# A change to a kernel

A Trainium2 kernel in Tile for eight cores. Each change is traced through the code before it is run; then its result is given, and at the end why.

## The inputs

From the reference program:

~~~python
D_MODEL = 1024
BATCH = 1
SEQ = 1024
DEPTH = 2
GRID_W = 64
CTX_LEN = 256
N_MIXERS = 2
N_LRU_LAYERS = (DEPTH + 1) // 2
N_ATTN_LAYERS = DEPTH // 2
LRU_WIDTH = D_MODEL
LRU_BLOCKS = 8
LRU_BLOCK_W = LRU_WIDTH // LRU_BLOCKS
CONV_W = 4
LRU_C = 8.0
HEAD_DIM = 128
N_HEADS = D_MODEL // HEAD_DIM
N_KV_HEADS = 2
GROUP = N_HEADS // N_KV_HEADS
WINDOW = 128
QBLOCK = 128
QKV_WIDTH = (N_HEADS + 2 * N_KV_HEADS) * HEAD_DIM
ROPE_BASE = 10000.0
N_EXPERTS = 16
EXPERT_FF = 1024
CAPACITY_FACTOR = 2
NORM_EPS = 1e-6
NEG_INF = -1e30
kernel_name = "hybrid_rglru_swa_ecmoe_diffusion"
_drawn_inputs = setup_float32
def setup_float32(seed: int = 0) -> dict:
    key = jax.random.key(0)
    ks = jax.random.split(key, 24)
    f32 = jnp.float32
    nrm = lambda k, shape, s: jax.random.normal(k, shape, f32) * s
    u = jax.random.uniform(ks[12], (N_LRU_LAYERS, 2, LRU_WIDTH), f32, minval=0.9, maxval=0.999)
    p = u ** (1.0 / LRU_C)
    lru_lambda = jnp.log(p) - jnp.log1p(-p)
    return {
        "x": nrm(ks[0], (BATCH, SEQ, D_MODEL), 1.0),
        "c": nrm(ks[1], (BATCH, D_MODEL), 1.0),
        "ctx": nrm(ks[2], (BATCH, CTX_LEN, D_MODEL), 1.0),
        "c_ctx": nrm(ks[3], (D_MODEL,), 1.0),
        "ada_w": nrm(ks[4], (DEPTH, D_MODEL, 6 * D_MODEL), 0.5 * D_MODEL ** -0.5),
        "ada_b": nrm(ks[5], (DEPTH, 6 * D_MODEL), 0.02),
        "norm1_g": 1.0 + nrm(ks[6], (DEPTH, D_MODEL), 0.02),
        "norm2_g": 1.0 + nrm(ks[7], (DEPTH, D_MODEL), 0.02),
        "lru_w_in": nrm(ks[8], (N_LRU_LAYERS, D_MODEL, 2 * LRU_WIDTH), D_MODEL ** -0.5),
        "lru_conv_w": nrm(ks[9], (N_LRU_LAYERS, CONV_W, LRU_WIDTH), CONV_W ** -0.5),
        "lru_conv_b": nrm(ks[10], (N_LRU_LAYERS, LRU_WIDTH), 0.02),
        "lru_gate_w": nrm(ks[11], (N_LRU_LAYERS, 2, LRU_BLOCKS, LRU_BLOCK_W, 2 * LRU_BLOCK_W), LRU_BLOCK_W ** -0.5),
        "lru_gate_b": nrm(ks[13], (N_LRU_LAYERS, 2, LRU_BLOCKS, 2 * LRU_BLOCK_W), 0.02),
        "lru_lambda": lru_lambda,
        "lru_w_out": nrm(ks[14], (N_LRU_LAYERS, LRU_WIDTH, D_MODEL), LRU_WIDTH ** -0.5),
        "attn_w_qkv": nrm(ks[15], (N_ATTN_LAYERS, D_MODEL, QKV_WIDTH), D_MODEL ** -0.5),
        "attn_sink": nrm(ks[16], (N_ATTN_LAYERS, N_HEADS), 0.5),
        "attn_w_o": nrm(ks[17], (N_ATTN_LAYERS, N_HEADS * HEAD_DIM, D_MODEL), (N_HEADS * HEAD_DIM) ** -0.5),
        "moe_router": nrm(ks[18], (DEPTH, D_MODEL, N_EXPERTS), D_MODEL ** -0.5),
        "moe_w_gate": nrm(ks[19], (DEPTH, N_EXPERTS, D_MODEL, EXPERT_FF), D_MODEL ** -0.5),
        "moe_w_up": nrm(ks[20], (DEPTH, N_EXPERTS, D_MODEL, EXPERT_FF), D_MODEL ** -0.5),
        "moe_w_down": nrm(ks[21], (DEPTH, N_EXPERTS, EXPERT_FF, D_MODEL), EXPERT_FF ** -0.5),
        "final_g": 1.0 + nrm(ks[22], (D_MODEL,), 0.02),
    }
def setup_float32(seed=0):
    import zlib
    import numpy as np
    out = dict(_drawn_inputs(seed))
    spreads = {}
    factors = {'norm1_g': 4.123, 'norm2_g': 7.689, 'lru_gate_b': 8.0, 'attn_sink': 8.0, 'final_g': 2.856}
    for name, (base, spread) in spreads.items():
        noise = np.random.default_rng([zlib.crc32(name.encode()), seed]).standard_normal(out[name].shape)
        drawn = base * np.exp(spread * noise) if base else spread * noise
        out[name] = __import__('jax').numpy.asarray(drawn.astype(out[name].dtype))
    for name, factor in factors.items():
        out[name] = (out[name] * factor).astype(out[name].dtype)
    return out
def setup_inputs():
    return {k: jnp.asarray(v).astype(jnp.bfloat16) for k, v in setup_float32(0).items()}
~~~

## The kernel

This version passes the check below. Parts that the changes do not touch are left out, as marked.

~~~python
import numpy as np
import ml_dtypes
from contextlib import ExitStack
from concourse import mybir
import concourse.bass as bass
BF = mybir.dt.bfloat16
FH = mybir.dt.float16
F32 = mybir.dt.float32
I32 = mybir.dt.int32
ALU = mybir.AluOpType
AF = mybir.ActivationFunctionType
AX = mybir.AxisListType
E8 = ("core_a", "core_b", "hbm")
GROUPS = [list(range(8))]
EPS = 1e-6
NA = 3
def input_shard_spec():
    return {
        "moe_w_gate": (None, E8, None, None),
        "moe_w_up": (None, E8, None, None),
        "moe_w_down": (None, E8, None, None),
        "lru_conv_w": (None, None, E8),
        "lru_conv_b": (None, E8),
        "lru_gate_w": (None, None, E8, None, None),
        "lru_gate_b": (None, None, E8, None),
        "lru_lambda": (None, None, E8),
    }
# ... lines 28 to 62 left out
def kernel(tc, ins, outs):
    nc = tc.nc
    V, S, T, Gp, SY = nc.vector, nc.scalar, nc.tensor, nc.gpsimd, nc.sync
    cst_np, cs_np, mask_np, sel_np, tk_np, cfh_np, id_np = _tables()
    cfh_d = nc.inline_tensor(cfh_np, name="cfh_tab")
# ... lines 68 to 76 left out
    SYNC = mybir.DependencyInfo(mybir.DependencyClass.Sync, mybir.DependencyReason.DATA)
    def after(later, earlier):
        tc.add_manual_dep(later.ins, earlier.ins.name, SYNC, reason="load order")
    def xchg(dst, src, repeat=None, rearrange=None):
        with tc.collective(replica_groups=GROUPS, shared_outs=[dst], sems=1) as cc:
            inc = cc.remote_dma_broadcast_einops(dst, src, remote_sem=cc.sems[0], repeat=repeat, rearrange=rearrange)
            cc.wait_inc(cc.sems[0], inc, acquire=[dst])
    def gather8(dst, src):
        xchg(dst, src, repeat="R p f -> S p R f")
    def a2a(dst, src):
        xchg(dst, src, rearrange="R p S f -> S p R f")
    es = ExitStack()
    cp = es.enter_context(tc.sbuf_pool(name="const", bufs=1))
    wp = es.enter_context(tc.sbuf_pool(name="wring", bufs=8))
    sp = es.enter_context(tc.sbuf_pool(name="small", bufs=3))
    ps = es.enter_context(tc.psum_pool(name="ps", bufs=4))
    ps2 = es.enter_context(tc.psum_pool(name="psw", bufs=2))
    def bank(dt=F32):
        return ps.tile([128, 512], F32, name="a") if dt == F32 else ps.tile([128, 1024], dt, name="at", tag="a")
    def bank2():
        return ps2.tile([128, 1024], F32, name="b")
    neghalf = cp.tile([128, 32], F32, name="neghalf")
    Gp.memset(neghalf[:], -0.5)
    def rstd_of(ms, n, np_=128):
        v = sp.tile([128, n], F32, name=f"rv{n}")
        V.tensor_scalar(v[0:np_], ms, 1.0 / 1024, EPS, op0=ALU.mult, op1=ALU.add)
        r = sp.tile([128, n], F32, name=f"rr{n}")
        Gp.tensor_tensor(r[0:np_], v[0:np_], neghalf[0:np_, 0:n], op=ALU.pow)
        return r
    man = tc.manual_schedule(engines={mybir.EngineType.PE, mybir.EngineType.Activation, mybir.EngineType.DVE, mybir.EngineType.Pool})
    man.__enter__()
    ident_t = cp.tile([128, 128], BF, name="ident")
    ident = ident_t[:]
    SY.dma_start(out=ident, in_=id_d[:, :])
    warm = cp.tile([128, 2], F32, name="warm")
    V.memset(warm[:], 0.0)
    S.activation(warm[:, 0:1], warm[:, 1:2], AF.Tanh)
    rows = cp.tile([36, 128], BF, name="rows")
# ... lines 115 to 119 left out
    rowsB = cp.tile([9, 128], BF, name="rowsB")
    rows2 = cp.tile([26, 128], BF, name="rows2")
    cst = cp.tile([128, 130], F32, name="cst")
    lp_stack = ExitStack()
    lp = lp_stack.enter_context(tc.sbuf_pool(name="lru", bufs=1))
    gt_ = lp_stack.enter_context(tc.sbuf_pool(name="lrut", bufs=2))
    slot = lambda: wp.tile([128, 4096], BF, name="w")
    sl0, sl1, sl2, sl3, sl4, sl5, sl6, sl7 = [slot() for _ in range(8)]
    kf8 = lambda v, f: v.rearrange("p (k f) -> p k f", f=f)
    def ada_load(t, l, off, width):
        SY.dma_start(out=t, in_=ins["ada_w"][l, :, bass.ds(pid * width + off, width)].rearrange("(k p) f -> p k f", p=128))
        return t
# ... lines 132 to 137 left out
    gwt = lp.tile([128, 2, 256], BF, name="gw")
    gw = gwt[:]
    for n_, i2 in enumerate((4, 0, 1, 2, 3)):
        if n_ == 1:
            SY.dma_start(out=w_in[:, :, 1, :], in_=ins["lru_w_in"][0, :, bass.ds(pid * 128 + 1024, 128)].rearrange("(k p) f -> p k f", p=128))
            late.append(SY.dma_start(out=rowsB[0:4, :], in_=ins["lru_conv_w"][0]))
            late.append(SY.dma_start(out=rowsB[4:5, :], in_=ins["lru_conv_b"][:, :]))
            late.append(SY.dma_start(out=rowsB[5:9, :], in_=ins["lru_gate_b"][0].rearrange("d o (g p) -> (d o g) p", p=128)))
        if n_ == 3:
            late.append(SY.dma_start(out=cst[:], in_=cst_d[:, :]))
        xk[i2] = kf8(xslot[i2], 1024)
        xld = SY.dma_start(out=xk[i2], in_=(xsrc[0][:, 2 * i2:2 * i2 + 2, :] if i2 < 4 else xsrc[1]))
        if n_:
            late.append(xld)
    SY.dma_start(out=gw, in_=ins["lru_gate_w"][0, :, 0].rearrange("d i j -> i d j"))
    SY.dma_start(out=w_in[:, :, 0, :], in_=ins["lru_w_in"][0, :, bass.ds(pid * 128, 128)].rearrange("(k p) f -> p k f", p=128))
# ... lines 154 to 163 left out
    sel = cp.tile([48, 2, 128], BF, name="sel")
    SY.dma_start(out=sel[:].rearrange("p e m -> p (e m)"), in_=sel_d[bass.ds(pid, 1), :, :].rearrange("o k m -> (o k) m"))
    tk = cp.tile([128, 2], I32, name="tk")
    SY.dma_start(out=tk[:], in_=tk_d[bass.ds(pid, 1), :, :].rearrange("o k m -> (o k) m"))
    chf = cp.tile([128, 640], FH, name="chf")
    SY.dma_start(out=chf[:], in_=cfh_d[:, :])
    csn = cp.tile([128, 256], F32, name="csn")
    SY.dma_start(out=csn[:], in_=cs_d[bass.ds(pid, 1), :, :].rearrange("o k m -> (o k) m"))
    msk = cp.tile([128, 640], BF, name="msk")
    SY.dma_start(out=msk[:], in_=mask_d[bass.ds(pid, 1), :, :].rearrange("o k m -> (o k) m"))
    snk_r = cp.tile([128, 8], BF, name="snk_r")
    SY.dma_start(out=snk_r[:], in_=ins["attn_sink"][:, :].to_broadcast([128, 8]))
    rbs = []
    for l in range(2):
        rb = cp.tile([128, 8, 16], BF, name=f"rb{l}")
# ... lines 179 to 181 left out
    def wload(src, h):
        t = wp.tile([128, 8, 512], BF, name="w")
        v = src.rearrange("(k p) f -> p k f", p=128)[:, :, h * 512:(h + 1) * 512]
        for q in range(2):
            loads.append(SY.dma_start(out=t[:, 4 * q:4 * q + 4, :], in_=v[:, 4 * q:4 * q + 4, :]))
        return t
    def wload2(src):
        return [wload(src, 0), wload(src, 1)]
    identf = cst[:, 0:128]
    onesf = cst[:, 128:129]
    onesb_t = cp.tile([128, 128], BF, name="onesb")
    onesb = onesb_t[:]
    V.memset(onesb, 1.0)
    uhl = [[lp.tile([128, 1027], FH, name=f"ul{q}") for q in range(2)], [lp.tile([128, 259], FH, name=f"uc{q}") for q in range(2)]]
# ... lines 196 to 199 left out
    def colsof(r, n, name):
        pt = bank(BF)
        T.transpose(pt[:, 0:n], r[:], ident[0:n, 0:n])
        c_ = cp.tile([128, n], F32, name=name)
        V.tensor_copy(c_[:], pt[:, 0:n])
        return c_
# ... lines 206 to 208 left out
    sth = cp.tile([128, 16], F32, name="sth")
    S.activation(sth[:], col[:, 0:16], AF.Tanh, scale=0.5)
    sf = cp.tile([128, 16], F32, name="sf")
    V.scalar_tensor_tensor(sf[:], sth[:], 1.0, col[:, 0:16], op0=ALU.add, op1=ALU.mult)
    sfv = sf[:].rearrange("p (s k) -> p k s", s=2)
    sT = cp.tile([128, 8, 4], FH, name="sT")
# ... lines 215 to 217 left out
    kc = cp.tile([128, 2], F32, name="kc")
    labs = sp.tile([128, 2], F32, name="labs")
    V.scalar_tensor_tensor(labs[:], lam, -1.0, lam, op0=ALU.mult, op1=ALU.min)
    le = sp.tile([128, 2], F32, name="le")
    S.activation(le[:], labs[:], AF.Exp)
    ll = sp.tile([128, 2], F32, name="ll")
    S.activation(ll[:], le[:], AF.Ln, bias=1.0)
    S.activation(warm[:, 0:1], warm[:, 1:2], AF.Tanh)
    lm = sp.tile([128, 2], F32, name="lm")
    V.tensor_scalar(lm[:], lam, 0.0, 4.0, op0=ALU.min, op1=ALU.mult)
    def ada_pe(w, nb, pt, o=0):
        for b in range(nb):
            for k in range(8):
                T.matmul(pt[:, 4 * (o + b):4 * (o + b) + 4], w[:, k, b * 128:(b + 1) * 128], sT[:, k, :], start=k == 0, stop=k == 7)
        return (pt[:, 4 * o:4 * (o + nb)].rearrange("p (b s) -> p b s", s=4),)
    def ada_ev(dst, pv, nb, bias):
        V.tensor_tensor(dst, pv[:, :, 0:2], bias.unsqueeze(2).to_broadcast([128, nb, 2]), op=ALU.add)
        return V.tensor_tensor(dst, dst, pv[:, :, 2:4], op=ALU.add)
    adA = cp.tile([128, 2, 2], F32, name="adA")
# ... lines 237 to 239 left out
    modA0 = cp.tile([128, 8, 4], F32, name="modA0")
# ... lines 241 to 243 left out
    av = [lp.tile([128, 1280], F32, name=f"av{d}") for d in range(2)]
    bv = [lp.tile([128, 1280], F32, name=f"bv{d}") for d in range(2)]
    hv = [lp.tile([128, 1280], F32, name=f"hv{d}") for d in range(2)]
    rsx = cp.tile([128, 10], F32, name="rsx")
    s1 = cp.tile([128, 8, 2], F32, name="s1")
    sh1h = cp.tile([128, 8, 4], FH, name="sh1h")
    ws1 = lp.tile([128, 4096], FH, name="ws1")
    ws = [t[:].bitcast(FH).rearrange("p (q s k f) -> p q s k f", q=2, s=2, k=8) for t in (sl7, ws1)]
    ub = cp.tile([128, 2, 2], F32, name="ub")
    xT = lp.tile([128, 8, 1280], BF, name="xT")
    rbc = lp.tile([128, 1280], F32, name="rbc")
    yv = lp.tile([128, 1280], F32, name="yv")
    xb = lp.tile([128, 1280], F32, name="xb")
    xbh = lp.tile([128, 1280], FH, name="xbh")
    xbl = lp.tile([128, 1280], FH, name="xbl")
    dg = lp.tile([128, 4, 128], BF, name="dg")
    hgb = cp.tile([128, 4], F32, name="hgb")
    CH = [(1024, 256, 1), (0, 512, 0), (512, 512, 0)]
    xtp = [None] * 10
    def x_T(i2):
        pt = ps2.tile([128, 2048], BF, name="bx", tag="b")
        for i in (0, 1):
            for k in range(8):
                T.transpose(pt[:, i * 1024 + k * 128:i * 1024 + (k + 1) * 128], xk[i2][:, i, k * 128:(k + 1) * 128], ident)
            xtp[2 * i2 + i] = pt[:, i * 1024:(i + 1) * 1024].rearrange("p (k t) -> p k t", k=8)
    def evac(i, e):
        if e is S:
            S.activation(xT[:, :, i * 128:(i + 1) * 128], xtp[i], AF.Copy)
        else:
            V.tensor_copy(xT[:, :, i * 128:(i + 1) * 128], xtp[i])
    def stat(i, e):
        xi = xk[i // 2][:, i % 2, :]
        jk = av[0 if e is S else 1][:].bitcast(BF)[:, 0:1024]
        if e is S:
            S.activation(jk, xi, AF.Square, accum_out=rsx[:, i:i + 1])
        else:
            V.scalar_tensor_tensor(jk, xi, 1.0, xi, op0=ALU.mult, op1=ALU.mult, accum_out=rsx[:, i:i + 1])
    def row_rstd(i0, n):
        return i0, n, rstd_of(rsx[:, i0:i0 + n], n)
    def row_bc(i0, n, r):
        pt = bank()
        for i in range(n):
            T.matmul(pt[:, i * 128:(i + 1) * 128], r[:, i:i + 1].to_broadcast([128, 128]), identf, start=True, stop=True)
        S.activation(rbc[:, i0 * 128:(i0 + n) * 128], pt[:, 0:n * 128], AF.Copy)
    tv = lambda tmp: tmp[:, 0:1024].rearrange("p (k f) -> p k f", k=8)
    def ws_tmp(hf, s, e, tmp):
        e.tensor_tensor(tv(tmp), w_in[:, :, hf, :], s1[:, :, s:s + 1].to_broadcast([128, 8, 128]), op=ALU.mult)
    def ws_hi(hf, s, tmp):
        S.activation(ws[hf][:, 0, s], tv(tmp), AF.Copy)
    def ws_lo(hf, s, e, tmp):
        e.tensor_tensor(ws[hf][:, 1, s], tv(tmp), ws[hf][:, 0, s], op=ALU.subtract)
    def mk_ub(hf):
        pt = bank()
        for k in range(8):
            T.matmul(pt[:, 0:4], w_in[:, k, hf, :], sh1h[:, k, :], start=k == 0, stop=k == 7)
        V.tensor_copy(ub[:, hf, :], pt[:, 0:2])
        V.tensor_tensor(ub[:, hf, :], ub[:, hf, :], pt[:, 2:4], op=ALU.add)
    def u_mm(ci, hf):
        o, n, s = CH[ci]
        pt = bank() if hf else bank2()
        for q in range(2):
            for k in range(8):
                T.matmul(pt[:, 0:n], ws[hf][:, q, s, k, :], xT[:, k, o:o + n], start=k == 0 and q == 0, stop=k == 7 and q == 1)
        return pt
    def u_ev(ci, pt):
        o, n, s = CH[ci]
        t = hv[0][:, o:o + n]
        V.tensor_tensor(t, pt[:, 0:n], rbc[:, o:o + n], op=ALU.mult)
        oo = 0 if s else o
        hi, lo = uhl[s][0][:, 1 + oo:1 + oo + n], uhl[s][1][:, 1 + oo:1 + oo + n]
        S.activation(hi, t, AF.Identity, bias=ub[:, 1, s:s + 1])
        V.scalar_tensor_tensor(lo, t, ub[:, 1, s:s + 1], hi, op0=ALU.add, op1=ALU.subtract)
    def conv(ci):
        o, n, s = CH[ci]
        pt = bank()
        oo = 0 if s else o
        for q in range(2):
            for k in range(4):
                T.matmul(pt[:, 0:n], dg[:, k, :], uhl[s][q][:, oo + k:oo + k + n], start=k == 0 and q == 0, stop=k == 3 and q == 1)
        S.activation(xbh[:, o:o + n], pt[:, 0:n], AF.Identity, bias=colB[:, 4:5])
        V.tensor_scalar(xb[:, o:o + n], pt[:, 0:n], colB[:, 4:5], None, op0=ALU.add)
        V.tensor_tensor(xbl[:, o:o + n], xb[:, o:o + n], xbh[:, o:o + n], op=ALU.subtract)
    gst = {}
    def gate_a(ci, d):
        o, n, s = CH[ci]
        pr, pi = bank(), bank()
        for g_, pp in ((0, pr), (1, pi)):
            T.matmul(pp[:, 0:n], gw[:, d, g_ * 128:(g_ + 1) * 128], xbh[:, o:o + n], start=True, stop=False)
            T.matmul(pp[:, 0:n], gw[:, d, g_ * 128:(g_ + 1) * 128], xbl[:, o:o + n], start=False, stop=True)
        thr = gt_.tile([128, 512], F32, name="thr")
        S.activation(thr[:, 0:n], pr[:, 0:n], AF.Tanh, scale=0.5, bias=hgb[:, 2 * d:2 * d + 1])
        a_ = av[d][:, o:o + n]
        S.activation(a_, thr[:, 0:n], AF.Exp, scale=kc[:, d:d + 1], bias=kc[:, d:d + 1])
        a2 = gt_.tile([128, 512], F32, name="a2")
        Gp.tensor_tensor(a2[:, 0:n], a_, a_, op=ALU.mult)
        tl = gt_.tile([128, 512], F32, name="tl")
        S.activation(tl[:, 0:n], thr[:, 0:n], AF.Tanh, scale=kc[:, d:d + 1], bias=kc[:, d:d + 1])
        thi = gt_.tile([128, 512], F32, name="thi")
        S.activation(thi[:, 0:n], pi[:, 0:n], AF.Tanh, scale=0.5, bias=hgb[:, 2 * d + 1:2 * d + 2])
        gst[ci, d] = a2, tl, thi
    def gate_b(ci, d):
        o, n, s = CH[ci]
        a2, tl, thi = gst[ci, d]
        V.scalar_tensor_tensor(hv[d][:, o:o + n], thi[:, 0:n], 1.0, xb[:, o:o + n], op0=ALU.add, op1=ALU.mult)
        V.scalar_tensor_tensor(bv[d][:, o:o + n], a2[:, 0:n], 1.0, tl[:, 0:n], op0=ALU.add, op1=ALU.mult)
    def y_ev(ci, pt):
        o, n, s = CH[ci]
        V.tensor_tensor(yv[:, o:o + n], pt[:, 0:n], rbc[:, o:o + n], op=ALU.mult)
    def sqrt_(ci, d):
        o, n, s = CH[ci]
        S.activation(bv[d][:, o:o + n], bv[d][:, o:o + n], AF.Sqrt, scale=-0.25)
    def scan(ci, d):
        o, n, s = CH[ci]
        sl = slice(o, o + n)
        V.tensor_tensor(bv[d][:, sl], bv[d][:, sl], hv[d][:, sl], op=ALU.mult)
        if d == 0:
            ini = 0.0 if s else (hv[0][:, 1279:1280] if o == 0 else hv[0][:, o - 1:o])
            V.tensor_tensor_scan(hv[0][:, sl], av[0][:, sl], bv[0][:, sl], ini, op0=ALU.mult, op1=ALU.add)
        else:
            ini = 0.0 if s else hv[1][:, o + n:o + n + 1]
            r_ = lambda t: t[:, sl][:, ::-1]
            V.tensor_tensor_scan(r_(hv[1]), r_(av[1]), r_(bv[1]), ini, op0=ALU.mult, op1=ALU.add)
    identh, swaph, onesh, itD, itA = (chf[:, 128 * i:128 * (i + 1)] for i in range(5))
    rbf = [cp.tile([128, 8, 16], F32, name=f"rbf{l}") for l in range(2)]
    xcur = cp.tile([128, 1024], F32, name="xcur")
    xcT = cp.tile([128, 8, 32], F32, name="xcT")
    cols = {}
    def prep_cols():
        mR = modR[:].rearrange("p r (b s) -> p r b s", s=2)
        for nm, boff, nb, first in (("sc2_0", 0, 4, 16), ("sh2_0", 0, 4, 8), ("g1_0", 0, 4, 0), ("g2_0", 0, 4, 24), ("sh1_1", 4, 2, 0),
                                    ("sc1_1", 4, 2, 8), ("g1_1", 6, 4, 0), ("sh2_1", 6, 4, 8), ("sc2_1", 6, 4, 16), ("g2_1", 6, 4, 24)):
            t = cp.tile([128, 8, 2], F32, name=nm)
            r0 = first // nb
            Gp.tensor_copy(t[:].rearrange("p (r b) s -> p r b s", b=nb), mR[:, r0:r0 + 8 // nb, boff:boff + nb, :])
            cols[nm] = t
    def scal(name, sc, g):
        t = cp.tile([128, 8, 2], F32, name=name)
        V.scalar_tensor_tensor(t[:], cols[sc][:], 1.0, g.unsqueeze(2).to_broadcast([128, 8, 2]), op0=ALU.add, op1=ALU.mult)
        return t
    def bc_parts(name, parts):
        gcol = cols[name][:, :, 0]
        hi = cp.tile([128, 8], FH, name="bhi_" + name)
        V.tensor_copy(hi[:], gcol)
        src = [hi]
        if parts == 2:
            lo = cp.tile([128, 8], FH, name="blo_" + name)
            V.tensor_tensor(lo[:], gcol, hi[:], op=ALU.subtract)
            src.append(lo)
        return src
    def bcast(name, src):
        pt = bank2()
        for k in range(8):
            for q, sq_ in enumerate(src):
                T.matmul(pt[:, k * 128:(k + 1) * 128], sq_[:, k:k + 1].to_broadcast([128, 128]), identh, start=q == 0, stop=q == len(src) - 1)
        t = cp.tile([128, 1024], F32 if len(src) == 2 else FH, name="bc_" + name)
        S.activation(t[:], pt[:], AF.Copy)
        return t
    def rconst(l, s):
        pt = bank()
        for k in range(8):
            T.matmul(pt[0:16, 16:17], rbf[l][:, k, :], cols[f"sh2_{l}"][:, k, s:s + 1], start=k == 0, stop=k == 7)
        r16 = sp.tile([16, 1], F32, name="r16")
        V.tensor_copy(r16[:], pt[0:16, 16:17])
        return r16
    def rconst_bc(r16, name):
        pt = bank()
        T.matmul(pt[:, 0:16], r16[:].to_broadcast([16, 128]), identf[0:16, 0:16], start=True, stop=True)
        c_ = cp.tile([128, 16], F32, name=name)
        V.tensor_copy(c_[:], pt[:, 0:16])
        return c_
    def rscale(l, s):
        t = cp.tile([128, 8, 16], F32, name=f"rs{l}{s}")
        Gp.tensor_tensor(t[:], rbf[l][:], s2[l][:, :, s:s + 1].to_broadcast([128, 8, 16]), op=ALU.mult)
        return t
    x_T(4)
    stat(8, S)
    stat(9, S)
    V.scalar_tensor_tensor(s1[:], A0[:, 8:16, :], 1.0, n1c(0).unsqueeze(2).to_broadcast([128, 8, 2]), op0=ALU.add, op1=ALU.mult)
    V.tensor_copy(sh1h[:, :, 0:2], A0[:, 0:8, :])
    V.tensor_tensor(sh1h[:, :, 2:4], A0[:, 0:8, :], sh1h[:, :, 0:2], op=ALU.subtract)
    ws_tmp(1, 1, V, bv[0])
    ws_hi(1, 1, bv[0])
    evac(8, V)
    evac(9, V)
    colB = colsof(rowsB, 9, "colB")
    for k in range(4):
        Gp.tensor_scalar(dg[:, k, :], ident, colB[:, k:k + 1], None, op0=ALU.mult)
    V.tensor_scalar(hgb[:], colB[:, 5:9], 0.5, None, op0=ALU.mult)
    mk_ub(1)
    rr = row_rstd(8, 2)
    ws_lo(1, 1, V, bv[0])
    ws_tmp(1, 0, V, bv[1])
    x_T(0)
    ux0 = u_mm(0, 1)
    evac(0, V)
    stat(0, S)
    ws_hi(1, 0, bv[1])
    evac(1, V)
    x_T(1)
    ws_lo(1, 0, V, bv[1])
    evac(2, V)
    evac(3, V)
    x_T(2)
    stat(1, S)
    stat(2, S)
    stat(3, S)
    row_bc(*rr)
    rr = row_rstd(0, 4)
    evac(4, V)
    evac(5, V)
    x_T(3)
    stat(4, S)
    stat(5, S)
    row_bc(*rr)
    stat(6, S)
    stat(7, S)
    u_ev(0, ux0)
    ux1 = u_mm(1, 1)
    evac(6, V)
    evac(7, V)
    rr = row_rstd(4, 4)
    ws_tmp(0, 1, Gp, bv[0])
    row_bc(*rr)
    conv(0)
    u_ev(1, ux1)
    ux2 = u_mm(2, 1)
    ws_tmp(0, 0, Gp, bv[1])
    gate_a(0, 0)
    gate_a(0, 1)
    ws_hi(0, 1, bv[0])
    ws_lo(0, 1, Gp, bv[0])
    u_ev(2, ux2)
    ws_hi(0, 0, bv[1])
    ws_lo(0, 0, Gp, bv[1])
    col2 = colsof(rows2, 26, "col2")
    mk_ub(0)
    adR = cp.tile([128, 10, 2], F32, name="adR")
    pta = bank()
    ada_todo = [ada_pe(w, nb, pta, o) + (o, nb) for (w, o, nb) in ((awB0, 0, 4), (awA1, 4, 2), (awB1, 6, 4))]
    conv(1)
    conv(2)
    gate_b(0, 0)
    gate_b(0, 1)
    for pv, o, nb in ada_todo:
        ada_ev(adR[:, o:o + nb, :], pv, nb, col2[:, o:o + nb])
    for l in range(2):
        Gp.tensor_copy(rbf[l][:], rbs[l][:])
    Gp.tensor_copy(xcur[:], xo_b)
    modR = cp.tile([128, 8, 20], F32, name="modR")
    gather8(modR[:], adR[:].rearrange("p b s -> p (b s)"))
    gate_a(1, 0)
    gate_a(2, 1)
    prep_cols()
    y0 = u_mm(0, 0)
    gate_b(1, 0)
    gate_b(2, 1)
    y_ev(0, y0)
    sqrt_(0, 0)
    sqrt_(0, 1)
    sqrt_(1, 0)
    sqrt_(2, 1)
    gate_a(2, 0)
    y2 = u_mm(2, 0)
    s2 = [scal(f"s2_{l}", f"sc2_{l}", n2c(l)) for l in range(2)]
    s1b = scal("s1b", "sc1_1", n1c(1))
    bsrc = [(nm, bc_parts(nm, 2 if nm == "g1_0" else 1)) for nm in ("g1_0", "g2_0", "g1_1", "g2_1")]
    scan(0, 0)
    scan(0, 1)
    scan(1, 0)
    gate_a(1, 1)
    y1 = u_mm(1, 0)
    scan(2, 1)
    gate_b(2, 0)
    y_ev(2, y2)
    gate_b(1, 1)
    rsc = [[rscale(0, 0), rscale(0, 1)], [rscale(1, 0)]]
    sqrt_(2, 0)
# ... lines 521 to 525 left out
    bcs = {nm: bcast(nm, src) for nm, src in bsrc[:2]}
    ptx = bank(BF)
    for k in range(8):
        T.transpose(ptx[:, k * 32:(k + 1) * 32], xc_b[:, k * 128:(k + 1) * 128], ident[0:32, 0:32])
    scan(2, 0)
    scan(1, 1)
    z = cp.tile([128, 8, 320], FH, name="z")
    zz = []
    for ci, n0 in ((0, 0), (2, 4), (1, 0)):
        o, n, s = CH[ci]
        t0, t1 = hv[0][:, o:o + n], hv[1][:, o:o + n]
        (V if ci == 1 else Gp).tensor_tensor(t0, t0, t1, op=ALU.add)
        V.tensor_tensor(t1, t0, yv[:, o:o + n], op=ALU.mult)
        if s:
            zz.append((t1.rearrange("p (r t) -> p r t", r=8), z[:, :, 256:288], z[:, :, 288:320]))
        else:
            zz.append((t1.rearrange("p (r t) -> p r t", r=4), z[:, n0:n0 + 4, 0:128], z[:, n0:n0 + 4, 128:256]))
        S.activation(zz[-1][1], zz[-1][0], AF.Copy)
        if len(zz) > 1:
            V.tensor_tensor(zz[-2][2], zz[-2][0], zz[-2][1], op=ALU.subtract)
    V.tensor_tensor(zz[-1][2], zz[-1][0], zz[-1][1], op=ALU.subtract)
    zr = cp.tile([128, 8, 320], FH, name="zr")
    S.activation(warm[:, 0:1], warm[:, 1:2], AF.Exp)
# ... lines 549 to 554 left out
    snk = cp.tile([128, 8], F32, name="snk")
    V.tensor_copy(snk[:], snk_r[:])
    w_out = wload2(ins["lru_w_out"][0])
    def addgate(src, bc, h, n=512):
        sl = slice(h * n, (h + 1) * n)
        t = mt.tile([128, 512], F32, name="gt")
        V.tensor_tensor(t[:, 0:n], src, bc[:, sl], op=ALU.mult)
        V.tensor_tensor(xcur[:, sl], t[:, 0:n], xcur[:, sl], op=ALU.add)
    def ctx_add(src, g):
        t = mt.tile([128, 8, 32], F32, name="ct", bufs=1)
        V.tensor_tensor(t[:], src, g.to_broadcast([128, 8, 32]), op=ALU.mult)
        V.tensor_tensor(xcT[:], t[:], xcT[:], op=ALU.add)
    def half_stats(h, ms, n=512):
        jk = mt.tile([128, 512], BF, name="jk2")
        S.activation(jk[:, 0:n], xcur[:, h * n:(h + 1) * n], AF.Square, accum_out=ms[:, h:h + 1])
    def rstd2(ms):
        t = sp.tile([128, 1], F32, name="mssum")
        V.reduce_sum(t[:], ms[:], axis=AX.X)
        return rstd_of(t[:], 1)
    def experts_early(l):
        we = {}
        for e, h in ((0, 0), (0, 1), (1, 0)):
            we["g", e, h] = wload(ins["moe_w_gate"][l, e], h)
            we["u", e, h] = wload(ins["moe_w_up"][l, e], h)
        return we
    def experts_late(l, we, gate):
        n = len(loads)
        we["g", 1, 1] = wload(ins["moe_w_gate"][l, 1], 1)
        we["u", 1, 1] = wload(ins["moe_w_up"][l, 1], 1)
        for h in range(2):
            for e in range(2):
                we["d", e, h] = wload(ins["moe_w_down"][l, e], h)
        for ld in loads[n:]:
            after(ld, gate)
    we0 = experts_early(0)
    def moe(l, we, proj_w, proj_lhs, proj_bc, ctx_norm):
        has_ctx = l == 0
        W = 160 if has_ctx else 128
        sh2 = cols[f"sh2_{l}"]
        bg2 = bcs[f"g2_{l}"]
        JA = 8 - NA
        XN = mp.tile([128, 8, 1024], FH, name="XN")
        R = mp.tile([128, 2, 1024], F32, name="R")
        xf = mp.tile([128, 1024], F32, name="xf", tag="Pw2")
        xg = mp.tile([128, 8, 2, W], FH, name=f"xg{l}")
        ms = sp.tile([128, 2], F32, name="msl")
        def lat_mm(h):
            pt = bank()
            for k in range(8):
                ls = proj_lhs(k)
                for q, l_ in enumerate(ls):
                    T.matmul(pt[:], l_, proj_w[h][:, k, :], start=k == 0 and q == 0, stop=k == 7 and q == len(ls) - 1)
            return pt
        def key_exp(np_, lp_, rstd, rc):
            lg = sp.tile([128, 16], F32, name="lg")
            V.scalar_tensor_tensor(lg[0:np_], lp_, rstd, rc, op0=ALU.mult, op1=ALU.add)
            mx = sp.tile([128, 1], F32, name="mx")
            V.reduce_max(mx[0:np_], lg[0:np_], axis=AX.X, negate=True)
            ex = sp.tile([128, 16], F32, name="ex")
            sm = sp.tile([128, 1], F32, name="sm")
            S.activation(ex[0:np_], lg[0:np_], AF.Exp, bias=mx[0:np_], accum_out=sm[0:np_])
            return ex, sm
        def key_make(np_, ex, sm, tkc, dst):
            V.reciprocal(sm[0:np_], sm[0:np_])
            ky = sp.tile([128, 16], F32, name="ky")
            V.tensor_scalar(ky[0:np_], ex[0:np_], sm[0:np_], 1e-30, op0=ALU.mult, op1=ALU.add)
            ki = sp.tile([128, 16], I32, name="ki")
            V.tensor_scalar(ki[0:np_], ky[0:np_].bitcast(I32), -1024, tkc, op0=ALU.bitwise_and, op1=ALU.bitwise_or)
            k3 = sp.tile([128, 48], BF, name="k3")
            kf_ = ki[0:np_].bitcast(F32)
            rem = sp.tile([128, 16], F32, name="krem")
# ... lines 626 to 638 left out
        if has_ctx:
            ptv = pcx[:, 0:512].rearrange("p (m t) -> p m t", m=8)
            cth = mt.tile([128, 8, 32], F32, name="cth", bufs=1)
# ... lines 642 to 644 left out
            sq = mt.tile([128, 8, 32], F32, name="sq", tag="ct", bufs=1)
# ... lines 646 to 654 left out
        if has_ctx:
            rsC = rstd_of(cps[0:32, 0:1], 1, 32)
            exC = key_exp(32, cps[0:32, 16:32], rsC[0:32], rcb[l][1][0:32])
            KCs = mp.tile([48, 32], BF, name="KCs")
# ... lines 659 to 679 left out
        if has_ctx:
            KTc = mp.tile([48, 8, 32], BF, name="KTc")
            gather8(KTc[:], KCs[:])
        exL = key_exp(128, lps[:, 0:16], rs[:], rcb[l][0][:])
        KTs = mp.tile([48, 128], BF, name="KTs")
        key_make(128, *exL, tk[:, 0:1], KTs[:])
        KT = mp.tile([48, 8, 128], BF, name="KT")
        gather8(KT[:], KTs[:])
        xn = mt.tile([128, 1024], FH, name="xn2", bufs=1)
        V.tensor_scalar(xn[:], xcur[:], rs[:], None, op0=ALU.mult)
        gather8(XN[:], xn[:])
        if has_ctx:
            xnc = mt.tile([32, 1024], FH, name="xnc", bufs=1)
            S.activation(xnc[:], xcp[0:32, :], AF.Copy, scale=rsC[0:32])
            XC = mp.tile([32, 8, 1024], FH, name="XC", tag="part")
# ... lines 695 to 702 left out
            kcc = mp.tile([128, 4], F32, name="kcc")
            V.tensor_copy(kcc[:], kp2[:, 0:4])
            Rc = mp.tile([128, 512], F32, name="Rc")
            S.activation(Rc[:], rpc[:], AF.Copy)
            Ccs = []
            for e in range(2):
                for j in range(2):
                    C = mt.tile([128, 256], BF, name="Cc", bufs=4)
                    V.tensor_scalar(C[:], Rc[:, e * 256:(e + 1) * 256], kcc[:, 2 * j + e:2 * j + e + 1], None, op0=ALU.is_lt)
                    Ccs.append(C)
        kcol = mp.tile([128, 16], F32, name="kcol")
# ... lines 714 to 716 left out
        Gm = mp.tile([128, 8, 2, 128], FH, name="Gm")
        Pw = mp.tile([128, 2, 1024], FH, name="Pw", tag="Pw2")
        JO = (0, 7, 1, 2, 6, 3, 4, 5)
        st = {}
        def keys_bc(e):
            rp = bank2()
            for h in range(2):
                T.matmul(rp[:, h * 512:(h + 1) * 512], sel[:, e, :], KT[:, 4 * h:4 * h + 4, :], start=True, stop=True)
            if e == 0:
                V.tensor_copy(kcol[:], kcp[:, 0:16])
                V.tensor_copy(R[:, e, 0:512], rp[:, 0:512])
            else:
                S.activation(R[:, e, 0:512], rp[:, 0:512], AF.Copy)
            S.activation(R[:, e, 512:1024], rp[:, 512:1024], AF.Copy)
            return rp
        def compare(e, rp):
            Cs = [None] * 8
            for j in JO:
                C = mt.tile([128, 1024], BF, name="C", bufs=8)
                Cs[j] = C
                kk = kcol[:, 2 * j + e:2 * j + e + 1]
                if j < JA:
                    V.tensor_scalar(C[:], R[:, e, :], kk, 2.0, op0=ALU.is_lt, op1=ALU.mult)
                else:
                    S.activation(C[:], rp[:], AF.Sign, scale=-1.0, bias=kk)
            st[e] = Cs
        def rank_mm(e):
            rkp = bank()
            for i in range(8):
                for jj, j in enumerate(JO):
                    T.matmul(rkp[:, i:i + 1], st[e][j][:, i * 128:(i + 1) * 128], onesb[:, 0:1], start=jj == 0, stop=jj == 7)
            rk = sp.tile([128, 8], F32, name="rk")
            V.tensor_copy(rk[:], rkp[:, 0:8])
            for i in range(8):
                V.tensor_scalar(Gm[:, i, e, :], itD if i < JA else itA, rk[:, i:i + 1], None, op0=ALU.is_equal)
# ... lines 752 to 766 left out
        def scatter_mat(e):
            gp_ = bank(FH)
            for j in range(8):
                T.transpose(gp_[:, j * 128:(j + 1) * 128], Gm[:, j, e, :], identh)
            V.tensor_tensor(Pw[:, e, :], gp_[:], R[:, e, :], op=ALU.mult)
        hT = [mp.tile([128, 8, W], FH, name=f"hT{l}{e}") for e in range(2)]
        def gate_up(e, f0):
            pg, pu = bank(), bank()
            for pp, nm in ((pg, "g"), (pu, "u")):
                w = we[nm, e, f0 // 4]
                for f in range(2):
                    fc = (f0 + f) % 4
                    for k in range(8):
                        T.matmul(pp[:, f * W:(f + 1) * W], w[:, k, fc * 128:(fc + 1) * 128], xg[:, k, e, :], start=k == 0, stop=k == 7)
            sg = mt.tile([128, 2 * W], FH, name=f"sg{l}")
            S.activation(sg[:], pg[:, 0:2 * W], AF.Silu)
            V.scalar_tensor_tensor(hT[e][:, f0:f0 + 2, :].rearrange("p f c -> p (f c)"), sg[:], 0.0625, pu[:, 0:2 * W], op0=ALU.mult, op1=ALU.mult)
# ... lines 784 to 787 left out
        if has_ctx:
            Pc = mp.tile([128, 2, 256], FH, name="Pc")
            Gc = mp.tile([32, 8, 2, 32], FH, name="Gc")
# ... lines 791 to 794 left out
            Pct = mt.tile([128, 512], FH, name="Pct", bufs=1)
# ... lines 796 to 807 left out
            xcm = mt.tile([128, 8, 64], F32, name="xcm", tag="xnc", bufs=1)
# ... lines 809 to 824 left out
        NP = 4
        PWd = 1024 // NP
        y = mp.tile([128, 2, 1024], FH, name="y", tag="Gm")
        recv_ = mp.tile([128, NP, 8, PWd], FH, name="recv", tag="XN")
        recv = [recv_[:, h] for h in range(NP)]
        parts = mp.tile([128, NP, 8, PWd], FH, name="part")
        if has_ctx:
            yc = mp.tile([128, 2, 1024], FH, name="yc")
        def down(h):
            sl = slice(h * PWd, (h + 1) * PWd)
            hw = slice(h % 2 * PWd, (h % 2 + 1) * PWd)
            pt = bank()
            for e in range(2):
                for f in range(8):
                    T.matmul(pt[:, e * PWd:(e + 1) * PWd], hT[e][:, f, 0:128], we["d", e, h // 2][:, f, hw], start=f == 0, stop=f == 7)
            S.activation(y[:, :, sl], pt[:].rearrange("p (e f) -> p e f", e=2), AF.Copy, scale=16.0)
            if has_ctx:
                ptc = bank()
                for e in range(2):
                    for f in range(8):
                        j = f % 4
                        T.matmul(ptc[32 * j:32 * j + 32, e * PWd:(e + 1) * PWd], hT[e][:, f, 128:160], we["d", e, h // 2][:, f, hw], start=f < 4, stop=f >= 4, tile_position=(0, 32 * j))
                V.tensor_scalar(yc[:, :, sl], ptc[:].rearrange("p (e f) -> p e f", e=2), 16.0, None, op0=ALU.mult)
        def combine(h):
            sl = slice(h * PWd, (h + 1) * PWd)
            for i in range(0, 8, 2):
                pt = bank()
                for i2 in range(2):
                    for e in range(2):
                        T.matmul(pt[:, i2 * PWd:(i2 + 1) * PWd], Pw[:, e, (i + i2) * 128:(i + i2 + 1) * 128], y[:, e, sl], start=e == 0, stop=e == 1)
                dst = parts[:, h, i:i + 2, :].rearrange("p i f -> p (i f)")
                if i % 4:
                    S.activation(dst, pt[:], AF.Copy)
                else:
                    V.tensor_copy(dst, pt[:])
            a2a(recv[h], parts[:, h])
        ms4 = sp.tile([128, NP], F32, name="msl4")
        def total(h):
            pt = bank()
            for r in range(8):
                T.matmul(pt[:, 0:PWd], identh, recv[h][:, r, :], start=r == 0, stop=r == 7)
            addgate(pt[:, 0:PWd], bg2, h, PWd)
        if has_ctx:
            down(0)
# ... lines 869 to 874 left out
            pc = mp.tile([128, 8, 256], FH, name="pc", tag="xg0")
# ... lines 876 to 881 left out
            rc_ = mp.tile([128, 8, 256], FH, name="rc_", tag="R")
            a2a(rc_[:], pc[:])
            total(0)
            half_stats(0, ms4, PWd)
            combine(3)
            for h in (1, 2):
                total(h)
                half_stats(h, ms4, PWd)
            pt = bank()
            for r in range(8):
# ... lines 892 to 894 left out
            total(3)
            half_stats(3, ms4, PWd)
            return rstd2(ms4)
        fgb = mp.tile([128, 1024], BF, name="fgb")
        SY.dma_start(out=fgb[:], in_=ins["final_g"][:].unsqueeze(0).to_broadcast([128, 1024]))
        ov = out0.rearrange("(r p) f -> p r f", p=128)
        fo = mt.tile([128, 1024], FH, name="fo", tag="xn2", bufs=1)
        fas = []
        def fin(h):
            total(h)
            sl = slice(h * PWd, (h + 1) * PWd)
            V.scalar_tensor_tensor(fo[:, sl], xcur[:, sl], 0.0625, fgb[:, sl], op0=ALU.mult, op1=ALU.mult)
            half_stats(h, ms4, PWd)
        def fsend(h):
            if h % 2 == 0:
                fas.append(wp.tile([128, 2, 8, PWd], FH, name="w"))
            gather8(fas[h // 2][:, h % 2], fo[:, h * PWd:(h + 1) * PWd])
        down(0)
        down(1)
        combine(0)
# ... lines 915 to 923 left out
        fin(2)
        fsend(2)
        fin(3)
        fsend(3)
        rs = rstd2(ms4)
        rs16 = sp.tile([128, 1], F32, name="rs16")
        V.tensor_scalar(rs16[:], rs[:], 16.0, None, op0=ALU.mult)
        rsa = mp.tile([128, 8, 1], F32, name="rsa")
        gather8(rsa[:], rs16[:])
        for h in range(NP):
            fb = mt.tile([128, 8, PWd], BF, name="fb")
            for r in range(8):
                src = fas[h // 2][:, h % 2, r, :]
                if r % 3 == 2:
                    S.activation(fb[:, r, :], src, AF.Copy, scale=rsa[:, r, :])
                else:
                    V.tensor_scalar(fb[:, r, :], src, rsa[:, r, :], None, op0=ALU.mult)
            SY.dma_start(out=ov[:, :, h * PWd:(h + 1) * PWd], in_=fb[:])
    lp_stack.close()
    hTa = cp.tile([128, 8, 160], FH, name="hTa")
    def ctx_norm1():
        sq = mt.tile([128, 8, 32], F32, name="sq", tag="ct", bufs=1)
# ... lines 946 to 952 left out
        xnc = mt.tile([128, 8, 32], F32, name="cth", bufs=1)
        V.tensor_tensor(xnc[:], xcT[:], cps[:, 0:32].unsqueeze(1).to_broadcast([128, 8, 32]), op=ALU.mult)
        V.tensor_tensor(xnc[:], xnc[:], s1b[:, :, 1:2].to_broadcast([128, 8, 32]), op=ALU.mult)
        V.tensor_tensor(hTa[:, :, 128:160], xnc[:], cols["sh1_1"][:, :, 1:2].to_broadcast([128, 8, 32]), op=ALU.add)
    m0 = ExitStack()
    mp = m0.enter_context(tc.sbuf_pool(name="moe0", bufs=1, reuse_waits="tile"))
    mt = m0.enter_context(tc.sbuf_pool(name="moet0", bufs=2, reuse_waits="tile"))
    rs = moe(0, we0, w_out, lambda k: (zr[:, k, 0:128], zr[:, k, 128:256]), bcs["g1_0"], ctx_norm1)
    m0.close()
    ap_stack = ExitStack()
    mt = ap_stack.enter_context(tc.sbuf_pool(name="attnm", bufs=2, reuse_waits="tile"))
    ap = ap_stack.enter_context(tc.sbuf_pool(name="attn", bufs=1, reuse_waits="tile"))
    at = ap_stack.enter_context(tc.sbuf_pool(name="attnt", bufs=2, reuse_waits="tile"))
    wkv = wload(ins["attn_w_qkv"][0][:, 1024:1536], 0)
    wq = wload2(ins["attn_w_qkv"][0][:, 0:1024])
# ... lines 968 to 970 left out
    KV = ap.tile([128, 10, 640], FH, name="KV")
    Gp.memset(KV[:, 0, :], 0.0)
    Gp.memset(KV[:, 9, :], 0.0)
    hT = hTa
    sh1 = cols["sh1_1"]
    xn = mt.tile([128, 1024], FH, name="xn2", bufs=1)
    pt = bank(FH)
    for h in range(2):
        V.tensor_scalar(xn[:, h * 512:(h + 1) * 512], xcur[:, h * 512:(h + 1) * 512], rs[:], None, op0=ALU.mult)
        for k in range(4 * h, 4 * h + 4):
            T.transpose(pt[:, k * 128:(k + 1) * 128], xn[:, k * 128:(k + 1) * 128], identh)
    for k in range(8):
        if k % 2:
            S.activation(hT[:, k, 0:128], pt[:, k * 128:(k + 1) * 128], AF.Identity, scale=s1b[:, k, 0:1], bias=sh1[:, k, 0:1])
        else:
            V.tensor_scalar(hT[:, k, 0:128], pt[:, k * 128:(k + 1) * 128], s1b[:, k, 0:1], sh1[:, k, 0:1], op0=ALU.mult, op1=ALU.add)
    kvs = ap.tile([128, 640], FH, name="kvs")
    kp = bank()
# ... lines 989 to 992 left out
    kb = at.tile([128, 2, 128], FH, name="kb")
    V.tensor_copy(kb[:], kpv[:, :, 0:128])
    S.activation(kvs[:, 512:576].rearrange("p (g t) -> p g t", g=2), kpv[:, :, 128:160], AF.Copy)
    vp = bank()
    for k in range(8):
        T.matmul(vp[:, 0:256], hT[:, k, 0:128], wkv[:, k, 256:512], start=k == 0, stop=k == 7)
    S.activation(kvs[:, 256:512], vp[:, 0:256], AF.Copy)
    vcp = bank()
    for g in range(2):
        for k in range(8):
            T.matmul(vcp[:, g * 32:(g + 1) * 32], wkv[:, k, 256 + g * 128:384 + g * 128], hT[:, k, 128:160], start=k == 0, stop=k == 7)
    S.activation(kvs[:, 576:640], vcp[:, 0:64], AF.Copy)
    cosT, sinT = csn[:, 0:128], csn[:, 128:256]
    def rope(dst, src, n):
        rp = bank()
        T.matmul(rp[:, 0:n * 128], swaph, src.rearrange("p h t -> p (h t)"), start=True, stop=True)
        t2 = at.tile([128, 4, 128], F32, name="rt2")
        V.tensor_tensor(t2[:, 0:n, :], src, cosT.unsqueeze(1).to_broadcast([128, n, 128]), op=ALU.mult)
        t1 = at.tile([128, 4, 128], F32, name="rt1")
        V.tensor_tensor(t1[:, 0:n, :], rp[:, 0:n * 128].rearrange("p (h t) -> p h t", h=n), sinT.unsqueeze(1).to_broadcast([128, n, 128]), op=ALU.mult)
        V.tensor_tensor(dst, t1[:, 0:n, :], t2[:, 0:n, :], op=ALU.add)
    rope(kvs[:, 0:256].rearrange("p (g t) -> p g t", g=2), kb[:], 2)
    gather8(KV[:, 1:9, :], kvs[:])
    qr = ap.tile([128, 8, 128], FH, name="qr")
    qbs = []
    for g in range(2):
# ... lines 1019 to 1022 left out
        qb = at.tile([128, 4, 128], FH, name="qb")
# ... lines 1024 to 1028 left out
    Kw = ap.tile([128, 2, 640], FH, name="Kw")
    Vw = ap.tile([128, 5, 256], FH, name="Vw")
# ... lines 1031 to 1036 left out
    vct = at.tile([128, 2, 256], FH, name="vct")
# ... lines 1038 to 1045 left out
    nmx = ap.tile([128, 8], F32, name="nmx")
    den = ap.tile([128, 8], F32, name="den")
    on = ap.tile([128, 8, 128], FH, name="on")
    def att_score(h):
        g = h // 4
        sps = bank2()
        for c in range(2):
            T.matmul(sps[:, c * 512:c * 512 + 320], qr[:, h, :], Kw[:, g, c * 320:(c + 1) * 320], start=True, stop=False)
            w = 320 if c == 0 else 64
            T.matmul(sps[:, c * 512:c * 512 + w], ident, msk[:, c * 320:c * 320 + w], start=False, stop=True)
        sv = sps[:].rearrange("p (c k) -> p c k", c=2)[:, :, 0:320]
        mx = sp.tile([128, 1], F32, name="amx")
        V.reduce_max(mx[:], sv, axis=AX.XY)
        V.tensor_scalar(nmx[:, h:h + 1], mx[:], snk[:, h:h + 1], -1.0, op0=ALU.max, op1=ALU.mult)
        P = at.tile([128, 640], FH, name="AP", bufs=3)
        S.activation(P[:].rearrange("p (c k) -> p c k", c=2), sv, AF.Exp, bias=nmx[:, h:h + 1], accum_out=den[:, h:h + 1])
        return P
    def att_out(h, P):
        g, hh = h // 4, h % 4
        if hh == 0:
            ops_[g] = bank()
        tp = bank(FH)
        for c in range(5):
            T.transpose(tp[:, c * 128:(c + 1) * 128], P[:, c * 128:(c + 1) * 128], identh)
        PT = at.tile([128, 5, 128], FH, name="PT")
        if hh % 2:
            V.tensor_copy(PT[:], tp[:, 0:640].rearrange("p (c q) -> p c q", c=5))
        else:
            S.activation(PT[:], tp[:, 0:640].rearrange("p (c q) -> p c q", c=5), AF.Copy)
        for c in range(5):
            T.matmul(ops_[g][:, hh * 128:(hh + 1) * 128], PT[:, c, :], Vw[:, c, g * 128:(g + 1) * 128], start=c == 0, stop=c == 4)
        if hh == 3:
            hs = slice(4 * g, 4 * g + 4)
            esk = sp.tile([128, 4], F32, name="esk")
            V.tensor_tensor(esk[:], snk[:, hs], nmx[:, hs], op=ALU.add)
            S.activation(esk[:], esk[:], AF.Exp)
            V.tensor_tensor(esk[:], esk[:], den[:, hs], op=ALU.add)
            V.reciprocal(esk[:], esk[:])
            V.tensor_tensor(on[:, hs, :], ops_[g][:].rearrange("p (h t) -> p h t", h=4), esk[:].unsqueeze(2).to_broadcast([128, 4, 128]), op=ALU.mult)
            tp = bank(FH)
            for j in range(4):
                T.transpose(tp[:, j * 128:(j + 1) * 128], on[:, 4 * g + j, :], identh)
            S.activation(oTc[:, hs, :], tp[:, 0:512].rearrange("p (h t) -> p h t", h=4), AF.Copy)
    oTc = cp.tile([128, 8, 128], FH, name="oTc", tag="z")
    hist = []
    for h in range(8):
        hist.append((h, att_score(h)))
        if h >= 2:
            att_out(*hist[h - 2])
    att_out(*hist[6])
    att_out(*hist[7])
    ap_stack.close()
    m1 = ExitStack()
    mp = m1.enter_context(tc.sbuf_pool(name="moe1", bufs=1, reuse_waits="tile"))
    mt = m1.enter_context(tc.sbuf_pool(name="moet1", bufs=2, reuse_waits="tile"))
    moe(1, we1, wo, lambda k: (oTc[:, k, :],), bcs["g1_1"], None)
    m1.close()
    man.__exit__(None, None, None)
    es.close()
~~~

## The check

Each version is built for the chip and then run in the instruction-level simulator with its race detector on. The run must end, and the outputs must be finite and agree with the reference within bounds. A version can fail by a data race, a semaphore race, a deadlock, NaN or inf, wrong values, a read of memory that it has not written, or a refusal by the build. The simulator fills memory that was never written with NaN and refuses most reads of bytes that still belong to an earlier tile. Tile gives a tile its slot at its first write; tiles of one tag take their slots in the order in which the code first writes them, while other ready work may be reordered; a deadlock over slots is found when the kernel is built.

## Change 1, to the kernel above

~~~diff
--- before.py
+++ after.py
@@ -103,7 +103,8 @@
         r = sp.tile([128, n], F32, name=f"rr{n}")
         Gp.tensor_tensor(r[0:np_], v[0:np_], neghalf[0:np_, 0:n], op=ALU.pow)
         return r
-    man = tc.manual_schedule(engines={mybir.EngineType.PE, mybir.EngineType.Activation, mybir.EngineType.DVE, mybir.EngineType.Pool})
+    MANUAL = {mybir.EngineType.PE, mybir.EngineType.Activation, mybir.EngineType.DVE, mybir.EngineType.Pool}
+    man = tc.manual_schedule(engines=MANUAL)
     man.__enter__()
     ident_t = cp.tile([128, 128], BF, name="ident")
     ident = ident_t[:]
@@ -457,33 +458,37 @@
     row_bc(*rr)
     stat(6, S)
     stat(7, S)
+    evac(6, V)
     u_ev(0, ux0)
     ux1 = u_mm(1, 1)
-    evac(6, V)
     evac(7, V)
     rr = row_rstd(4, 4)
     ws_tmp(0, 1, Gp, bv[0])
-    row_bc(*rr)
     conv(0)
     u_ev(1, ux1)
     ux2 = u_mm(2, 1)
-    ws_tmp(0, 0, Gp, bv[1])
+    row_bc(*rr)
+    conv(1)
+    u_ev(2, ux2)
     gate_a(0, 0)
+    conv(2)
     gate_a(0, 1)
     ws_hi(0, 1, bv[0])
     ws_lo(0, 1, Gp, bv[0])
-    u_ev(2, ux2)
+    gate_b(0, 0)
+    ws_tmp(0, 0, Gp, bv[1])
+    gate_a(1, 0)
     ws_hi(0, 0, bv[1])
     ws_lo(0, 0, Gp, bv[1])
+    gate_b(0, 1)
+    gate_a(2, 1)
     col2 = colsof(rows2, 26, "col2")
     mk_ub(0)
     adR = cp.tile([128, 10, 2], F32, name="adR")
     pta = bank()
     ada_todo = [ada_pe(w, nb, pta, o) + (o, nb) for (w, o, nb) in ((awB0, 0, 4), (awA1, 4, 2), (awB1, 6, 4))]
-    conv(1)
-    conv(2)
-    gate_b(0, 0)
-    gate_b(0, 1)
+    gate_b(1, 0)
+    gate_b(2, 1)
     for pv, o, nb in ada_todo:
         ada_ev(adR[:, o:o + nb, :], pv, nb, col2[:, o:o + nb])
     for l in range(2):
@@ -491,12 +496,8 @@
     Gp.tensor_copy(xcur[:], xo_b)
     modR = cp.tile([128, 8, 20], F32, name="modR")
     gather8(modR[:], adR[:].rearrange("p b s -> p (b s)"))
-    gate_a(1, 0)
-    gate_a(2, 1)
     prep_cols()
     y0 = u_mm(0, 0)
-    gate_b(1, 0)
-    gate_b(2, 1)
     y_ev(0, y0)
     sqrt_(0, 0)
     sqrt_(0, 1)
@@ -898,7 +899,7 @@
         fgb = mp.tile([128, 1024], BF, name="fgb")
         SY.dma_start(out=fgb[:], in_=ins["final_g"][:].unsqueeze(0).to_broadcast([128, 1024]))
         ov = out0.rearrange("(r p) f -> p r f", p=128)
-        fo = mt.tile([128, 1024], FH, name="fo", tag="xn2", bufs=1)
+        fo = mt.tile([128, 1026], FH, name="fo", tag="xn2", bufs=1)
         fas = []
         def fin(h):
             total(h)
@@ -906,9 +907,9 @@
             V.scalar_tensor_tensor(fo[:, sl], xcur[:, sl], 0.0625, fgb[:, sl], op0=ALU.mult, op1=ALU.mult)
             half_stats(h, ms4, PWd)
         def fsend(h):
-            if h % 2 == 0:
-                fas.append(wp.tile([128, 2, 8, PWd], FH, name="w"))
-            gather8(fas[h // 2][:, h % 2], fo[:, h * PWd:(h + 1) * PWd])
+            n = PWd + (2 if h == NP - 1 else 0)
+            fas.append(wp.tile([128, 8, n], FH, name="w"))
+            gather8(fas[h][:], fo[:, h * PWd:h * PWd + n])
         down(0)
         down(1)
         combine(0)
@@ -924,20 +925,19 @@
         fin(2)
         fsend(2)
         fin(3)
+        rs = rstd2(ms4)
+        V.tensor_scalar(fo[:, 1024:1026].bitcast(F32), rs[:], 16.0, None, op0=ALU.mult)
         fsend(3)
-        rs = rstd2(ms4)
-        rs16 = sp.tile([128, 1], F32, name="rs16")
-        V.tensor_scalar(rs16[:], rs[:], 16.0, None, op0=ALU.mult)
-        rsa = mp.tile([128, 8, 1], F32, name="rsa")
-        gather8(rsa[:], rs16[:])
+        rsa = mp.tile([128, 8], F32, name="rsa")
+        V.tensor_copy(rsa[:], fas[3][:, :, PWd:PWd + 2].bitcast(F32).rearrange("p r o -> p (r o)"))
         for h in range(NP):
-            fb = mt.tile([128, 8, PWd], BF, name="fb")
+            fb = wp.tile([128, 8, PWd], BF, name="w")
             for r in range(8):
-                src = fas[h // 2][:, h % 2, r, :]
+                src = fas[h][:, r, 0:PWd]
                 if r % 3 == 2:
-                    S.activation(fb[:, r, :], src, AF.Copy, scale=rsa[:, r, :])
+                    S.activation(fb[:, r, :], src, AF.Copy, scale=rsa[:, r:r + 1])
                 else:
-                    V.tensor_scalar(fb[:, r, :], src, rsa[:, r, :], None, op0=ALU.mult)
+                    V.tensor_scalar(fb[:, r, :], src, rsa[:, r:r + 1], None, op0=ALU.mult)
             SY.dma_start(out=ov[:, :, h * PWd:(h + 1) * PWd], in_=fb[:])
     lp_stack.close()
     hTa = cp.tile([128, 8, 160], FH, name="hTa")
@@ -959,6 +959,7 @@
     mt = m0.enter_context(tc.sbuf_pool(name="moet0", bufs=2, reuse_waits="tile"))
     rs = moe(0, we0, w_out, lambda k: (zr[:, k, 0:128], zr[:, k, 128:256]), bcs["g1_0"], ctx_norm1)
     m0.close()
+    man.__exit__(None, None, None)
     ap_stack = ExitStack()
     mt = ap_stack.enter_context(tc.sbuf_pool(name="attnm", bufs=2, reuse_waits="tile"))
     ap = ap_stack.enter_context(tc.sbuf_pool(name="attn", bufs=1, reuse_waits="tile"))
@@ -1095,6 +1096,8 @@
     att_out(*hist[6])
     att_out(*hist[7])
     ap_stack.close()
+    man = tc.manual_schedule(engines=MANUAL)
+    man.__enter__()
     m1 = ExitStack()
     mp = m1.enter_context(tc.sbuf_pool(name="moe1", bufs=1, reuse_waits="tile"))
     mt = m1.enter_context(tc.sbuf_pool(name="moet1", bufs=2, reuse_waits="tile"))
~~~

### Trace

**Step 1. The hunks.**
- H1: the engine set gets the name `MANUAL`; same four engines.
- H2: `evac(6, V)` moves ahead of `u_ev(0, ux0)`. `row_bc(*rr)` for rows 4 to 7 moves behind `ux2`. `conv(1)`, `u_ev(2, ux2)` and `conv(2)` are re-interleaved with the gates. Touched: `uhl`, `rbc`, `xb*`, `av/bv/hv`, tag "a" (4 bufs), and thr/a2/tl/thi (2 bufs).
- H3: `gate_a(1,0)`, `gate_a(2,1)`, `gate_b(1,0)` and `gate_b(2,1)` move ahead of `gather8(modR...)`.
- H4: `fo` grows to 1026 columns.
- H5: `fsend` takes one "w" tile per send; the last send has 258 columns.
- H6: the rstd travels in `fo[:, 1024:1026]`; `rsa` is copied from `fas[3]`; `fb` moves to `wp`.
- H7 and H8: `man` is left before attention and entered again after it.

**Step 2. H1 and `evac(6, V)`.** `MANUAL` is bound before both uses. `evac(6, V)` reads `xtp[6]`, set by `x_T(3)` several lines earlier, and writes `xT` columns 768 to 895. `u_mm(1,1)` reads columns 0 to 511, so the two are disjoint. Nothing is wrong here.

**Step 3. Does each `u_ev` have its `rbc`?** `CH = [(1024, 256, 1), (0, 512, 0), (512, 512, 0)]`.
- `u_ev(0)` reads rbc 1024:1280, from `row_rstd(8, 2)`.
- `u_ev(1)` reads 0:512, from `row_rstd(0, 4)`, whose `row_bc` precedes `stat(6, S)`.
- `u_ev(2)` reads 512:1024, from `row_rstd(4, 4)`; the moved `row_bc(*rr)` now stands two lines above it.

All three stay written before they are read.

**Step 4. Does each `conv` have its `uhl`?** Writer, in `u_ev`: `hi, lo = uhl[s][0][:, 1 + oo:1 + oo + n], ...`. Reader, in `conv`: `uhl[s][q][:, oo + k:oo + k + n]` for k = 0..3.
- `conv(0)`: s=1, oo=0, n=256. It reads columns 0 to 258. `u_ev(0)` wrote 1 to 256; columns 0, 257 and 258 are padding, whose writer must be in the omitted lines.
- `conv(1)`: s=0, oo=0, n=512. k=0 reads 0 to 511, k=1 reads 1 to 512, k=2 reads 2 to 513, k=3 reads 3 to 514.
- `u_ev(1)` writes 1 to 512. `u_ev(2)`, with oo=512, writes 513 to 1024.

So `conv(1)` needs columns 513 and 514, which belong to `u_ev(2)`: the convolution looks two tokens ahead over the chunk border. The old order was `u_ev(2, ux2)` ... `conv(1)`, `conv(2)`. The new order is `row_bc(*rr)`, `conv(1)`, `u_ev(2, ux2)`.

**Step 5. Can anything repair that order?** PE, Activation and DVE are all in the manual schedule, which is still active at this point. Dependencies are taken in the order in which instructions are written. The matmuls of `conv(1)` therefore become readers ahead of the writes of `u_ev(2)`, and the edge between them is write-after-read: `u_ev(2)` is made to wait for `conv(1)`. That settles the order the wrong way round and leaves no race.

Did an earlier write fill 513 and 514? The tiles are `lp.tile([128, 1027], FH, name=f"ul{q}")` from a pool with bufs=1, and no printed line except `u_ev` writes them. Lines 196 to 199 stand right after the allocation and are left out. Width 1027 is one pad column on the left and two on the right, so the padding that must be filled is 0, 1025 and 1026. Whether a whole-tile fill stands there cannot be seen. With only the padding written, both columns are unwritten at k=2 (513) and k=3 (513, 514). With a zero fill, the values would be finite but tokens 510 and 511 would lose taps.

**Step 6. Where it goes.** The unwritten columns are moving operands of `T.matmul(pt[:, 0:n], dg[:, k, :], ...)`. They reach output columns 510 and 511 of `pt`, then `xbh`, `xb` and `xbl`, then the gates and both scans. Since scan d=0 carries state forward and d=1 carries it backward, the damage would spread through the sequence. The read itself is the first event.

**Step 7. `conv(2)` and the gates.** `conv(2)` reads 512 to 1026 after `u_ev(2)`; its data is ready apart from padding. For thr/a2/tl/thi, `gate_a(0,0)` and `gate_a(0,1)` take both slots. `gate_b(0,0)` precedes `gate_a(1,0)`, and `gate_b(0,1)` precedes `gate_a(2,1)`, so every third tile finds a freed slot. No cycle forms.

**Step 8. Scratch overlaps.** `ws_tmp(0, 1, Gp, bv[0])` uses bv[0] 0:1024. `gate_b(0,0)` writes 1024:1280. `gate_b(1,0)` writes bv[0] 0:512 only after `ws_lo(0, 1, ...)`. `gate_b(2,1)` writes bv[1] 512:1024 after `ws_lo(0, 0, ...)`. hv[0] 0:512 is scratch in `u_ev(1)` and is rewritten later by `gate_b(1,0)`. In tag "a", each `ux` bank is read out before the fourth later tile has to be taken, and `pta` is held across code that allocates no further bank. These places hold.

**Step 9. The final send.** `fo[:, 1024:1026]` begins at byte 2048, and one fp32 fits the two fp16 elements. `V.tensor_scalar(... .bitcast(F32), rs[:], 16.0 ...)` writes it before `fsend(3)`. In `fas[3]` the row pitch is 258 × 2 = 516 bytes and the field starts at byte 512, both multiples of 4, as the Trainium skill's SBUF page asks for operand starts. The tile takes 8 × 258 × 2 = 4128 bytes of an 8192-byte slot. `rsa[:, r:r + 1]` is a [128, 1] scalar.

**Step 10. The ring.** Four `fas` and four `fb` fit eight slots. The `fas` tiles can take gate and up slots that were freed earlier. The `fb` tiles come after the last `down`, so the down weights' slots are free. No wait circle appears.

**Step 11. Leaving `man`.** Attention becomes reorderable. Data edges remain tracked, and tiles of one tag are first written in code order. The printed lines show no fault there.

**Step 12. Weighing.** The fault of steps 4 and 5 occurs on every schedule: `conv(1)` reads `uhl[0][q]` columns 513 and 514 before `u_ev(2)` writes them. The expected failure is a read of unwritten memory. NaN is the symptom that would follow, and wrong values are the alternative if the unseen lines fill the whole tile.

Verdict before the run: it reads memory that it has not written, or goes out of bounds (chance of passing: 3 in 100).

### Result

The version read memory that it had not written, or went out of bounds.

~~~text
concourse.bass_interp.WorkerFailure: Worker process crashed during simulation: 1 (exit code 1), 2 (exit code 1), 3 (exit code 1), 4 (exit code 1), 5 (exit code 1), 6 (exit code 1), 7 (exit code 1), 8 (exit code 1)
Worker 1 raised RuntimeError: Attempt to read data for sbuf tensor ul0_186 (id: 31) accessed memory that's partially uninitialized
(The other workers' errors are in this exception's `raised`, and on stderr.)
~~~

## Why change 1 failed

Another version passed the same check. Against the failing version:

~~~diff
--- before.py
+++ after.py
@@ -468,9 +468,9 @@
     u_ev(1, ux1)
     ux2 = u_mm(2, 1)
     row_bc(*rr)
+    gate_a(0, 0)
+    u_ev(2, ux2)
     conv(1)
-    u_ev(2, ux2)
-    gate_a(0, 0)
     conv(2)
     gate_a(0, 1)
     ws_hi(0, 1, bv[0])
@@ -926,10 +926,11 @@
         fsend(2)
         fin(3)
         rs = rstd2(ms4)
-        V.tensor_scalar(fo[:, 1024:1026].bitcast(F32), rs[:], 16.0, None, op0=ALU.mult)
+        V.tensor_scalar(fo[:, 1024:1025], rs[:], 16.0, None, op0=ALU.mult)
+        V.scalar_tensor_tensor(fo[:, 1025:1026], rs[:], 16.0, fo[:, 1024:1025], op0=ALU.mult, op1=ALU.subtract)
         fsend(3)
         rsa = mp.tile([128, 8], F32, name="rsa")
-        V.tensor_copy(rsa[:], fas[3][:, :, PWd:PWd + 2].bitcast(F32).rearrange("p r o -> p (r o)"))
+        V.tensor_tensor(rsa[:], fas[3][:, :, PWd], fas[3][:, :, PWd + 1], op=ALU.add)
         for h in range(NP):
             fb = wp.tile([128, 8, PWd], BF, name="w")
             for r in range(8):
~~~

`conv(1)` runs with oo = 0 and n = 512 and reads `uhl[s][q][:, oo + k:oo + k + n]`: for k = 2 columns 2 to 513, for k = 3 columns 3 to 514. `u_ev(1, ux1)` writes columns 1 to 512. Columns 513 and 514 come from `u_ev(2, ux2)`, which writes 513 to 1024. The change put `conv(1)` above `u_ev(2, ux2)`, so the matmuls with `dg[:, 2, :]` and `dg[:, 3, :]` read one and two columns that nothing had filled. The message names `ul0`, which is `uhl[0][0]`, and "partially uninitialized", which fits; the exact instruction is not printed, so k = 2 is only the likely first. The message also shows that the left-out lines had not filled the whole of `ul0` before that read.

The message fits the rule used in step 5: dependencies follow written order, so the later write can only be made to wait for the earlier read.

In the passing kernel `u_ev(2, ux2)` stood above `conv(1)`. The repair restores that by placing `gate_a(0, 0)`, `u_ev(2, ux2)` and then `conv(1)`, which is a cure. On a chip the same order would convolve stale bytes into tokens 510 and 511 and, through the scans, onward (not run).

The trace in hindsight. The forecast was right, and for the real cause. Step 4 decided it, with the column counts, and step 5 showed that scheduling could not mend the order. The recounted numbers hold: 513 and 514, the 516-byte pitch, 4128 bytes in an 8192-byte slot. The open doubt of step 5, whether left-out lines fill the whole tile, is settled by the message: they do not. Step 8 closed the "a" banks in one sentence without a bank-by-bank count, and step 11 closed attention's reordering briefly; the version reached the simulator, so its build, which finds deadlocks over slots, found none in those banks. The failing run stopped too early to test attention, but the passing version keeps the early exit from `man` and passed. Step 9's fp32 field, written through a bitcast, was replaced in the passing version by two fp16 parts; no run shows whether it would have failed.

To carry over. When a chunked convolution is moved ahead of the evacuation of the next chunk, compute the columns of its last taps: a look-ahead past the chunk border needs the next chunk's write to come earlier in the code.
